# A change to a kernel

A Trainium2 kernel in Tile. Each change is traced through the code before it is run; then its result is given, and at the end why.

## The inputs

From the reference program:

~~~python
D_MODEL = 1024
BATCH = 1
SEQ = 1024
DEPTH = 1
N_META = 16
SSD_HEAD_DIM = 64
SSD_INNER = D_MODEL
SSD_HEADS = SSD_INNER // SSD_HEAD_DIM
SSD_GROUPS = 2
SSD_STATE = 128
SSD_CONV = 4
CHUNK = 128
SB_HEAD_DIM = 64
SB_WIDTH = D_MODEL
SB_HEADS = SB_WIDTH // SB_HEAD_DIM
Q_BLOCK = 128
MIX_WIDTH = SSD_INNER + SB_WIDTH
D_FF = 256 * ((8 * D_MODEL // 3 + 255) // 256)
FFN_CONV = 3
EPS = 1e-6
XBC_WIDTH = SSD_INNER + 2 * SSD_GROUPS * SSD_STATE
OFF_Z = 0
OFF_XBC = OFF_Z + SSD_INNER
OFF_DT = OFF_XBC + XBC_WIDTH
OFF_Q = OFF_DT + SSD_HEADS
OFF_K = OFF_Q + SB_WIDTH
OFF_V = OFF_K + SB_WIDTH
IN_COLS = OFF_V + SB_WIDTH
D_MIX = D_MODEL
NORM_EPS = 1e-6
GLA_HEADS = 4
GLA_DK = 64
GLA_DV = 128
GLA_KW = GLA_HEADS * GLA_DK
GLA_VW = GLA_HEADS * GLA_DV
GLA_GATE_RANK = 16
GLA_TAU = 16.0
GLA_CHUNK = 64
RWKV_HEAD = 64
RWKV_W = D_MIX - GLA_VW
RWKV_HEADS = RWKV_W // RWKV_HEAD
RWKV_DECAY_RANK = 64
RWKV_A_RANK = 64
RWKV_GN_EPS = 64e-5
GLA_IN = sum(GLA_SPLITS)
def setup_inputs(seed=0):
    out = dict(first_inputs(seed))
    for name, value in second_inputs(seed + 1).items():
        if name != "x":
            out[name + "_2"] = value
    return out
def setup_inputs(seed=0):
    import zlib
    import numpy as np
    out = dict(_drawn_inputs(seed))
    spreads = {}
    factors = {'ssd_conv_b': 5.757,
     'ffn_conv_b': 8.0,
     'gla_gate_bias_2': 5.15,
     'gla_norm_w_2': 4.399,
     'rwkv_w_up_2': 5.16,
     'rwkv_a0_2': 6.796,
     'rwkv_k_k_2': 15.944,
     'rwkv_k_a_2': 3.761,
     'rwkv_ln_w_2': 4.801,
     'rwkv_ln_b_2': 22.3}
    for name, (base, spread) in spreads.items():
        noise = np.random.default_rng([zlib.crc32(name.encode()), seed]).standard_normal(out[name].shape)
        drawn = base * np.exp(spread * noise) if base else spread * noise
        out[name] = __import__('jax').numpy.asarray(drawn.astype(out[name].dtype))
    for name, factor in factors.items():
        out[name] = (out[name] * factor).astype(out[name].dtype)
    return out
~~~

## The kernel

This version passes the check below. Parts that the changes do not touch are left out, as marked.

~~~python
from contextlib import ExitStack
import numpy as np
import concourse.bass as bass
import concourse.tile as tile
from concourse import mybir
F32 = mybir.dt.float32
F32R = mybir.dt.float32r
AF = mybir.ActivationFunctionType
ALU = mybir.AluOpType
PSUM = bass.MemoryType.PSUM
D = 1024
SEQ = 1024
META = 16
L = META + SEQ
SKIP = 14
NY = L - SKIP
KD = 8
NT = 9
TW = 114
T0 = 128
GW = 342
FF = 2816
KF = FF // 128
EPS = 1e-6
TOFF = [0] + [T0 + TW * i for i in range(NT - 1)]
TLEN = [T0] + [TW] * (NT - 1)
PIECES = [(0, 356), (356, 342), (698, 342)]
C_XBC, C_DT, C_Q, C_K, C_V = 1024, 2560, 2576, 3600, 4624
VECS = {}
NVEC = 0
def _vec(name, n):
    global NVEC
    VECS[name] = (NVEC, n)
    NVEC += n
for _n, _c in (
    ("mix_pre_g", 8), ("ssd_norm_g", 8), ("sb_norm_g", 8), ("mix_post_g", 8),
    ("ffn_pre_g", 8), ("ffn_post_g", 8), ("norm_w_2", 8), ("final_norm_w_2", 8),
    ("conv_w0", 12), ("conv_w1", 12), ("conv_w2", 12), ("conv_w3", 12), ("conv_b", 12),
    ("ssd_d", 8),
    ("fconv_w0", 22), ("fconv_w1", 22), ("fconv_w2", 22), ("fconv_b", 22),
    ("mu", 13), ("w0", 4), ("a0", 4), ("k_k", 4), ("k_a", 4), ("r_k", 4),
    ("ln_w", 4), ("ln_b", 4), ("gla_b", 2), ("gla_g", 1),
):
    _vec(_n, _c)
W1_TILES = (
    [C_XBC + 1024 + 128 * i for i in range(4)]
    + [c for i in range(8) for c in (C_XBC + 128 * i, 128 * i)]
    + [c for i in range(8) for c in (C_Q + 128 * i, C_K + 128 * i, C_V + 128 * i)]
)
W1_BC = 0
W1_XZ = 4
W1_QKV = 20
L2_GQ, L2_GK, L2_GV, L2_GL, L2_GG, L2_R = 0, 256, 512, 1024, 1040, 1552
W2_TILES = (
    [L2_R + 1536]
    + [L2_R + 512 * j + 128 * i for i in range(4) for j in (1, 0, 2)]
    + [L2_R + 1664 + 128 * i for i in range(4)]
    + [L2_GQ + 128 * i for i in range(2)]
    + [L2_GK + 128 * i for i in range(2)]
    + [L2_GV + 128 * i for i in range(4)]
    + [L2_GG + 128 * i for i in range(4)]
)
class K:
    def __init__(self, ctx, tc, io, dump=None, stop=None):
        self.ctx, self.tc, self.nc, self.io = ctx, tc, tc.nc, io
        self.dump = dump or (lambda *a: None)
        self.stop = stop
        self.uid = 0
    def nm(self, s):
        self.uid += 1
        return f"{s}_{self.uid}"
    def t(self, pool, shape, tag, dt=F32, bufs=None):
        kw = {} if bufs is None else {"bufs": bufs}
        return pool.tile(list(shape), dt, tag=tag, name=self.nm(tag), **kw)
    def ps(self, tag):
        g = "mm" if tag == "mm" else "x"
        return self.pp.tile([128, 512], F32, tag=g, name=self.nm(tag), bufs=3 if g == "mm" else 5)
    def vec(self, name, i):
        return self.V[:, VECS[name][0] + i : VECS[name][0] + i + 1]
    def setup(self):
        ctx, tc, nc = self.ctx, self.tc, self.nc
        self.cp = ctx.enter_context(tc.tile_pool(name="cp", bufs=1))
        self.wp = ctx.enter_context(tc.tile_pool(name="wp", bufs=2))
        self.apool = ctx.enter_context(tc.tile_pool(name="ap", bufs=1))
        self.pp = ctx.enter_context(tc.tile_pool(name="pp", bufs=1, space=PSUM))
        self.dr = ctx.enter_context(tc.tile_pool(name="dr", bufs=1, space=bass.MemoryType.DRAM))
        c = self.cp
        self.V = self.t(c, [128, NVEC], "V")
        nc.sync.dma_start(out=self.V, in_=self.io["vec"])
        self.ident = self.t(c, [128, 128], "ident")
        nc.gpsimd.memset(self.ident, 0.0)
        nc.gpsimd.affine_select(
            out=self.ident, in_=self.ident, compare_op=ALU.not_equal, fill=1.0, base=0,
            pattern=[[-1, 128]], channel_multiplier=1,
        )
        self.ones = self.t(c, [128, 128], "ones")
        nc.vector.memset(self.ones, 1.0)
        self.tri = self.t(c, [128, 128], "tri")
        nc.gpsimd.affine_select(
            out=self.tri, in_=self.ones, compare_op=ALU.is_ge, fill=0.0, base=0,
            pattern=[[1, 128]], channel_multiplier=-1,
        )
    def split(self, hi, lo, src):
        self.nc.scalar.activation(hi, src, AF.Copy)
        self.nc.vector.tensor_tensor(lo, src, hi.bitcast(F32), ALU.subtract)
    def weight(self, src, m=128):
        nc = self.nc
        raw = self.t(self.wp, [128, KD, m], "wraw")
        nc.sync.dma_start(out=raw, in_=src)
        hi = self.t(self.wp, [128, KD, m], "whi", F32R)
        lo = self.t(self.wp, [128, KD, m], "wlo", F32R)
        self.split(hi, lo, raw)
        return hi, lo
    def mm3(self, out, w, xh, xl, cols, first=True, last=True):
        nc = self.nc
        wh, wl = w
        nk = wh.shape[1]
        for k in range(nk):
            nc.tensor.matmul(out, wh[:, k, :], xh[:, k, cols], start=first and k == 0, stop=False)
            nc.tensor.matmul(out, wh[:, k, :], xl[:, k, cols], start=False, stop=False)
            nc.tensor.matmul(out, wl[:, k, :], xh[:, k, cols], start=False, stop=last and k == nk - 1)
    def project_g(self, w, pieces, evac, m=128):
        for i, (off, n) in enumerate(pieces):
            ps = self.ps("mm")
            self.mm3(ps[:m, :n], w, self.ah, self.al, slice(off, off + n))
            evac(i, ps[:m, :n])
            yield
    def project(self, w, pieces, evac, m=128):
        for _ in self.project_g(w, pieces, evac, m):
            pass
    @staticmethod
    def weave(main, fill, rate):
        due = 0.0
        for _ in main:
            due += rate
            while due >= 1.0:
                due -= 1.0
                next(fill, None)
        for _ in fill:
            pass
    def rinv_c(self, pool, acc, nt, w, width, tag="ri_s"):
        nc = self.nc
        ps = self.ps("tr")
        for i in range(nt):
            nc.tensor.matmul(ps[:w, i : i + 1], acc[:, i * w : (i + 1) * w], self.ones[:, 0:1], start=True, stop=True)
        s = self.t(pool, [128, 16], tag)
        v = self.t(self.cp, [128, 16], "ri_v")
        a = self.t(self.cp, [128, 16], "ri_a")
        v, s, a = (x[:w, :nt] for x in (v, s, a))
        nc.vector.tensor_scalar(v, ps[:w, :nt], 1.0 / width, EPS, ALU.mult, ALU.add)
        self.rsqrt(s, v, a)
        return s
    def rinv_b(self, pool, s):
        nc = self.nc
        w, nt = s.shape
        R = self.t(pool, [128, nt * w], "ri_R")
        per = 512 // w
        for j in range(0, nt, per):
            n = min(per, nt - j)
            pr = self.ps("tr")
            for i in range(n):
                nc.tensor.matmul(
                    pr[:, i * w : (i + 1) * w], s[:, j + i : j + i + 1].to_broadcast([w, 128]),
                    self.ident[:w, :w], start=True, stop=True,
                )
            nc.scalar.activation(R[:, j * w : (j + n) * w], pr[:, : n * w], AF.Copy)
        return R
    def rinv(self, pool, acc, nt, w, width):
        return self.rinv_b(pool, self.rinv_c(self.cp, acc, nt, w, width))
    def sumsq(self, pool, acc, src, first):
        nc = self.nc
        if first:
            nc.scalar.activation(acc, src, AF.Square)
        else:
            sq = self.t(pool, list(acc.shape), "sq")
            nc.scalar.activation(sq, src, AF.Square)
            nc.vector.tensor_tensor(acc, acc, sq, ALU.add)
    def acts(self):
        self.ah = self.t(self.apool, [128, KD, L], "ah", F32R)
        self.al = self.t(self.apool, [128, KD, L], "al", F32R)
    def normalise(self, pool, k, src, g, R, n):
        nc = self.nc
        xn = self.t(pool, [128, n], "xn", bufs=2)
        nc.vector.scalar_tensor_tensor(xn, src, g, R, ALU.mult, ALU.mult)
        self.split(self.ah[:, k, :n], self.al[:, k, :n], xn)
    def norm_in(self):
        nc = self.nc
        with self.tc.tile_pool(name="n0", bufs=1) as p:
            xT = self.t(p, [128, KD, L], "xT")
            acc = self.t(p, [128, L], "acc")
            for k in range(KD):
                nc.sync.dma_start(out=xT[:, k, :], in_=self.io["xT"][k])
                self.sumsq(p, acc, xT[:, k, :], k == 0)
            R = self.rinv(p, acc, 10, 104, D)
            self.acts()
            for k in range(KD):
                self.normalise(p, k, xT[:, k, :], self.vec("mix_pre_g", k), R, L)
    def ssd(self):
        nc, tc = self.nc, self.tc
        with ExitStack() as st:
            p1 = st.enter_context(tc.tile_pool(name="s1", bufs=1))
            p = st.enter_context(tc.tile_pool(name="s2", bufs=1))
            ident = self.ident
            dtb = self.t(p1, [16, 1], "dtb")
            nc.sync.dma_start(out=dtb, in_=self.io["dt_bias"])
# ... lines 206 to 212 left out
            def ev_dt(i, ps):
                o, n = PIECES[i]
                nc.scalar.activation(dtf[:, o : o + n], ps, AF.Identity, bias=dtb)
            self.project(wdt, PIECES, ev_dt, m=16)
            dt = self.t(p1, [128, NT, 16], "dt")
            pt = self.ps("tr")
            for c in range(NT):
                nc.tensor.transpose(pt[: TLEN[c], 16 * c : 16 * c + 16], dtf[:, TOFF[c] : TOFF[c] + TLEN[c]], ident[:16, :16])
            xb = self.t(p1, [128, NT, 16], "xb")
            nc.gpsimd.memset(xb, 0.0)
            nc.vector.tensor_copy(xb[:, 0, :], pt[:, 0:16])
            nc.vector.tensor_copy(xb[:TW, 1:, :], pt[:TW, 16 : 16 * NT].rearrange("p (c h) -> p c h", h=16))
            self.softplus(p1, dt, xb, [128, NT, 16])
            self.dump("dt", dt)
            adt = self.t(p1, [128, NT, 16], "adt")
            nc.vector.tensor_tensor(adt, dt, negA[:, None, :].to_broadcast([128, NT, 16]), ALU.mult)
            acs = self.t(p1, [128, NT, 16], "acs")
            nc.gpsimd.memset(acs, 0.0)
            pa = self.ps("tr")
            pe = self.ps("tr")
            for c in range(NT):
# ... lines 234 to 248 left out
                ph = self.ps("tr")
# ... lines 250 to 269 left out
                def ev(i, ps):
                    o, n = PIECES[i]
                    nc.scalar.activation(u[:, 3 + o : 3 + o + n], ps, AF.Copy)
# ... lines 273 to 279 left out
            def bc(g):
                Bf = self.t(p, [128, L], "xf", bufs=2)
                yield from conv_tile(8 + g, Bf)
                C = self.t(p1, [128, L], f"C{g}")
# ... lines 284 to 288 left out
                for cs in ((0,), (1, 2, 3, 4), (5, 6, 7, 8)):
                    pt = self.ps("tr")
                    pc = self.ps("sc")
                    n = TLEN[cs[0]]
                    lo = SKIP if cs[0] == 0 else 0
                    for i, c in enumerate(cs):
                        o = TOFF[c]
                        nc.tensor.transpose(pt[:n, 128 * i : 128 * i + 128], Bf[:, o : o + n], ident)
                        nc.tensor.matmul(pc[:n, TW * i : TW * i + TW], Bf[:, o : o + n], C[:, o + lo : o + n], start=True, stop=True)
                    m = len(cs)
                    nc.scalar.activation(bt[:n, cs[0] : cs[0] + m, :], pt[:n, : 128 * m], AF.Copy)
                    nc.vector.tensor_tensor(
                        cb[:n, cs[0] : cs[0] + m, :], pc[:n, : TW * m].rearrange("p (c l) -> p c l", l=TW),
                        self.tri[:n, None, lo:n].to_broadcast([n, m, TW]), ALU.mult,
                    )
                    yield
                Btok.append(bt)
                CBm.append(cb)
            ssq = self.t(p1, [128, NY], "ssq")
            xz = {}
            def proj_xz(hp):
                xf = self.t(p, [128, L], "xf", bufs=2)
                sz = self.t(p, [128, NY], "sz", bufs=2)
                xz[hp] = xf, sz
                yield from conv_tile(hp, xf)
                wz = self.weight(self.io["w_in"][W1_XZ + 2 * hp + 1])
                yield from self.project_g(
                    wz, [(SKIP + GW * i, GW) for i in range(3)],
                    lambda i, ps: nc.scalar.activation(sz[:, GW * i : GW * i + GW], ps, AF.Silu),
                )
            def process(hp):
                g = hp // 4
                xf, sz = xz[hp]
                xd = self.t(p, [128, NT, 128], "xdt", bufs=1)
                xs = self.t(p, [128, NT, 128], "xds", bufs=1)
                for cs in ((0,), (1, 2, 3, 4), (5, 6, 7, 8)):
                    pt = self.ps("tr")
                    n = TLEN[cs[0]]
                    m = len(cs)
                    for i, c in enumerate(cs):
                        nc.tensor.transpose(pt[:n, 128 * i : 128 * i + 128], xf[:, TOFF[c] : TOFF[c] + n], ident)
                    for dst, src, sc in ((xd, pt[:n, : 128 * m].rearrange("p (c h d) -> p c h d", h=2, d=64), dt),
                                         (xs, None, dec)):
                        dv = dst[:n, cs[0] : cs[0] + m, :].rearrange("p c (h d) -> p c h d", h=2)
                        if src is None:
                            src = xd[:n, cs[0] : cs[0] + m, :].rearrange("p c (h d) -> p c h d", h=2)
                        s4 = sc[:n, cs[0] : cs[0] + m, 2 * hp : 2 * hp + 2, None].to_broadcast([n, m, 2, 64])
                        (nc.vector if dst is xd else nc.gpsimd).tensor_tensor(dv, src, s4, ALU.mult)
                    yield
                prev = self.t(p, [128, NT, 128], "prev", bufs=1)
                for c in range(NT - 1):
                    n = TLEN[c]
                    pst = self.ps("tr")
                    nc.tensor.matmul(pst[:, :128], Btok[g][:n, c, :], xs[:n, c, :], start=True, stop=True)
                    if c == 0:
                        nc.vector.tensor_copy(prev[:, 1, :], pst[:, :128])
                    else:
                        for h in range(2):
                            nc.vector.scalar_tensor_tensor(
                                prev[:, c + 1, 64 * h : 64 * h + 64], prev[:, c, 64 * h : 64 * h + 64],
                                cd[:, c, 2 * hp + h : 2 * hp + h + 1], pst[:, 64 * h : 64 * h + 64], ALU.mult, ALU.add,
                            )
                    if c % 2:
                        yield
                yg = self.t(p, [128, NY], "yg", bufs=2)
                for gi in range(3):
                    py = self.ps("pv")
                    for h in range(2):
                        hh = 2 * hp + h
                        l0 = SKIP + GW * gi
                        pb = self.ps("sc")
                        nc.tensor.matmul(
                            pb[:, :GW], sel[:, hh : hh + 1].to_broadcast([48, 128]), acsT[:, l0 : l0 + GW],
                            start=True, stop=True,
                        )
                        ea = self.t(p, [128, GW], "ea", bufs=2)
                        nc.scalar.activation(ea, pb[:, :GW], AF.Exp)
                        E = self.t(p, [128, GW], "E", bufs=2)
                        for i in range(3):
                            nc.vector.tensor_scalar(
                                E[:, TW * i : TW * i + TW], pb[:, TW * i : TW * i + TW],
                                acs[:, 3 * gi + i, hh : hh + 1], 0.0, ALU.subtract, ALU.min,
                            )
                        nc.scalar.activation(E, E, AF.Exp)
                        nc.vector.tensor_tensor(E, E, CBm[g][:, 3 * gi : 3 * gi + 3, :].rearrange("p c l -> p (c l)"), ALU.mult)
                        nc.vector.tensor_tensor(ea, ea, Cf[g][:, l0 : l0 + GW], ALU.mult)
                        for i in range(3):
                            c = 3 * gi + i
                            n = TLEN[c]
                            o = py[64 * h : 64 * h + 64, TW * i : TW * i + TW]
                            nc.tensor.matmul(o, xd[:n, c, 64 * h : 64 * h + 64], E[:n, TW * i : TW * i + TW], start=True, stop=c == 0)
                            if c:
                                nc.tensor.matmul(o, prev[:, c, 64 * h : 64 * h + 64], ea[:, TW * i : TW * i + TW], start=False, stop=True)
                        yield
                    ys = yg[:, GW * gi : GW * gi + GW]
                    nc.vector.scalar_tensor_tensor(
                        ys, xf[:, SKIP + GW * gi : SKIP + GW * gi + GW], self.vec("ssd_d", hp), py[:, :GW], ALU.mult, ALU.add
                    )
                    nc.vector.tensor_tensor(ys, ys, sz[:, GW * gi : GW * gi + GW], ALU.mult)
                self.sumsq(p, ssq, yg, hp == 0)
                nc.sync.dma_start(out=self.d_yg[hp], in_=yg)
                self.dump(f"yg{hp}", yg)
                yield
            for g in range(2):
                for _ in bc(g):
                    pass
            for _ in proj_xz(0):
                pass
            for hp in range(8):
                self.weave(process(hp), proj_xz(hp + 1) if hp < 7 else iter(()), 6 / 14)
            self.r_ssd = self.rinv_c(self.cp, ssq, NT, TW, D, "r_ssd")
    def attention(self):
        nc, tc = self.nc, self.tc
        with ExitStack() as st:
            p1 = st.enter_context(tc.tile_pool(name="t1", bufs=1))
            p = st.enter_context(tc.tile_pool(name="t2", bufs=1))
            ident = self.ident
            zero = self.t(p1, [128, 1], "zero")
            nc.gpsimd.memset(zero, 0.0)
            ssq = self.t(p1, [128, NY], "ssq")
            qkv = {}
            def proj(hp):
                s2 = {}
                qkv[hp] = s2
                for a, nmx in enumerate("qk"):
                    w = self.weight(self.io["w_in"][W1_QKV + 3 * hp + a])
                    hi = self.t(p, [128, L], nmx + "h", F32R, bufs=2 if nmx == "q" else 1)
                    lo = self.t(p, [128, L], nmx + "l", F32R, bufs=2 if nmx == "k" else 1)
                    def ev(i, ps):
                        o, n = PIECES[i]
                        self.split(hi[:, o : o + n], lo[:, o : o + n], ps)
                    yield from self.project_g(w, PIECES, ev)
                    second = lo if nmx == "q" else hi
                    for b in range(2):
                        s = self.t(p, [128, L], f"s{nmx}{b}", F32R, bufs=2)
                        for half, src in ((0, hi), (1, second)):
                            nc.sync.dma_start(
                                out=s[64 * half : 64 * half + 64, :].bitcast(F32), in_=src[64 * b : 64 * b + 64, :].bitcast(F32)
                            )
                        s2[nmx, b] = s
                    s2[nmx] = hi, lo
                w = self.weight(self.io["w_in"][W1_QKV + 3 * hp + 2])
                vf = self.t(p, [128, L], "vf")
                s2["v"] = vf
                def evv(i, ps):
                    o, n = PIECES[i]
                    nc.scalar.activation(vf[:, o : o + n], ps, AF.Copy)
                yield from self.project_g(w, PIECES, evv)
            def attend(hp):
                s2 = qkv[hp]
                vf = s2["v"]
                v2 = self.t(p, [128, NT, 2, 128], "v2", F32R, bufs=1)
                for cs in ((0,), (1, 2, 3, 4), (5, 6, 7, 8)):
                    pt = self.ps("tr")
                    n, m = TLEN[cs[0]], len(cs)
                    for i, c in enumerate(cs):
                        nc.tensor.transpose(pt[:n, 128 * i : 128 * i + 128], vf[:, TOFF[c] : TOFF[c] + n], ident)
                    src = pt[:n, : 128 * m].rearrange("p (c h d) -> p c h d", h=2, d=64)
                    self.split(v2[:n, cs[0] : cs[0] + m, :, 0:64], v2[:n, cs[0] : cs[0] + m, :, 64:128], src)
                yield
                o = self.t(p, [128, NY], "o", bufs=1)
                for b in range(2):
                    for g in range(3):
                        bts = []
                        for i in range(3 * g, 3 * g + 3):
                            W = T0 + TW * i
                            qc = slice(SKIP + TW * i, SKIP + TW * i + TW)
                            kp = self.t(p, [TW, L + 1], "kp", bufs=3)
                            bt = self.t(p, [TW, W], "bt", bufs=4)
                            nc.gpsimd.memset(kp[:, W : W + 1], 1.0)
                            npc = -(-W // 512)
                            step = -(-W // (2 * npc)) * 2
                            for c0 in range(0, W, step):
                                n = min(step, W - c0)
                                ps = self.ps("sc")
                                kc = slice(c0, c0 + n)
                                nc.tensor.matmul(ps[:TW, :n], s2["q", b][:, qc], s2["k", b][:, kc], start=True, stop=False)
                                nc.tensor.matmul(
                                    ps[:TW, :n], s2["q"][0][64 * b : 64 * b + 64, qc], s2["k"][1][64 * b : 64 * b + 64, kc],
                                    start=False, stop=True,
                                )
                                nc.scalar.activation(kp[:, kc], ps[:TW, :n], AF.Sigmoid, scale=-0.125)
                                nc.scalar.activation(bt[:, kc], ps[:TW, :n], AF.Sigmoid, scale=0.125)
                            dn = TLEN[i]
                            for x, fill in ((kp, 1.0), (bt, 0.0)):
                                nc.gpsimd.affine_select(
                                    out=x[:, W - dn : W], in_=x[:, W - dn : W], compare_op=ALU.is_gt, fill=fill,
                                    base=SKIP if i == 0 else 0, pattern=[[-1, dn]], channel_multiplier=1,
                                )
                            kr = kp[:, :W][:, ::-1]
                            nc.vector.tensor_tensor_scan(kr, kr, zero[:TW].to_broadcast([TW, W]), 1.0, ALU.mult, ALU.max)
                            nc.vector.tensor_tensor(bt, bt, kp[:, 1 : W + 1], ALU.mult)
                            bts.append(bt)
                            yield
                        pv = self.ps("pv")
                        nj = 3 * g + 3
                        for j in range(nj):
                            n = TLEN[j]
                            i0 = max(j, 3 * g) - 3 * g
                            pt = self.ps("tr")
                            for i in range(i0, 3):
                                nc.tensor.transpose(
                                    pt[:n, TW * i : TW * i + TW], bts[i][:, TOFF[j] : TOFF[j] + n], ident[:TW, :TW]
                                )
                            wh = self.t(p, [128, GW], "wh", F32R, bufs=2)
                            wl = self.t(p, [128, GW], "wl", F32R, bufs=2)
                            cs = slice(TW * i0, GW)
                            self.split(wh[:n, cs], wl[:n, cs], pt[:n, cs])
                            nc.tensor.matmul(pv[:, cs], v2[:n, j, b, :], wh[:n, cs], start=j == 0, stop=False)
                            nc.tensor.matmul(pv[:, cs], v2[:n, j, b, :], wl[:n, cs], start=False, stop=j == nj - 1)
                            if j % 3 == 2:
                                yield
                        tmp = self.t(p, [128, GW], "otmp", bufs=2)
                        rows = slice(64 * b, 64 * b + 64)
                        nc.scalar.activation(tmp[rows, :], pv[64:128, :GW], AF.Copy)
                        nc.vector.tensor_tensor(o[rows, GW * g : GW * g + GW], pv[0:64, :GW], tmp[rows, :], ALU.add)
                nc.sync.dma_start(out=self.d_o[hp], in_=o)
                self.dump(f"o{hp}", o)
                if hp == 0:
                    nc.scalar.activation(ssq, o, AF.Square)
                else:
                    sq = self.t(p, [128, L + 1], "kp", bufs=3)
                    nc.scalar.activation(sq[:, :NY], o, AF.Square)
                    nc.vector.tensor_tensor(ssq, ssq, sq[:, :NY], ALU.add)
                yield
            for _ in proj(0):
                pass
            for hp in range(8):
                self.weave(attend(hp), proj(hp + 1) if hp < 7 else iter(()), 9 / 32)
            self.r_sb = self.rinv_c(self.cp, ssq, NT, TW, D, "r_sb")
    def load_act(self, pool, src, n, tag="ld", bufs=2):
        x = self.t(pool, [128, n], tag, bufs=bufs)
        self.nc.sync.dma_start(out=x, in_=src)
        return x
    def residual(self, pool, mix, gname, Rm, res, n, skip, dst, gnext, nt, w):
        nc = self.nc
        acc = self.t(pool, [128, n], "racc")
        for m in range(8):
            x = self.load_act(pool, res(m), n, "res")
            nc.vector.scalar_tensor_tensor(mix[:, m, :], mix[:, m, :], self.vec(gname, m), Rm, ALU.mult, ALU.mult)
            nc.vector.tensor_tensor(mix[:, m, :], mix[:, m, :], x, ALU.add)
            self.sumsq(pool, acc, mix[:, m, :], m == 0)
            nc.sync.dma_start(out=dst[m], in_=mix[:, m, skip:])
        R = self.rinv(pool, acc, nt, w, D)
        self.acts()
        for k in range(KD):
            self.normalise(pool, k, mix[:, k, :], self.vec(gnext, k), R, n)
    def mix(self):
        nc, tc = self.nc, self.tc
        pieces = [(GW * i, GW) for i in range(3)]
        with tc.tile_pool(name="m1", bufs=1) as p:
            mix = self.t(p, [128, 8, NY], "mix")
            ssq = self.t(p, [128, NY], "ssq_mix")
            for half, (src, rc, g) in enumerate(((self.d_yg, self.r_ssd, "ssd_norm_g"), (self.d_o, self.r_sb, "sb_norm_g"))):
                R = self.rinv_b(p, rc)
                self.acts()
                for k in range(KD):
                    x = self.load_act(p, src[k], NY)
                    self.normalise(p, k, x, self.vec(g, k), R, NY)
                for m in range(8):
                    w = self.weight(self.io["w_out"][half, m])
                    def ev(i, ps):
                        d = mix[:, m, GW * i : GW * i + GW]
                        if half == 0:
                            nc.scalar.activation(d, ps, AF.Copy)
                        else:
                            nc.vector.tensor_tensor(d, ps, d, ALU.add)
                    self.project(w, pieces, ev)
                    if half:
                        self.sumsq(p, ssq, mix[:, m, :], m == 0)
            R = self.rinv(p, ssq, NT, TW, D)
            self.residual(p, mix, "mix_post_g", R, lambda m: self.io["xT"][m, :, SKIP:], NY, 2, self.d_h1, "ffn_pre_g", NT, TW)
            self.dump("h1", mix)
    def ffn(self):
        nc, tc = self.nc, self.tc
        p3 = [(GW * i, GW) for i in range(3)]
        p2 = [(512 * i, 512) for i in range(2)]
        off = NY - SEQ
        with ExitStack() as st:
            p = st.enter_context(tc.tile_pool(name="f1", bufs=1))
            f = self.t(p, [128, 8, SEQ], "f")
            ssq = self.t(p, [128, SEQ], "ssq_f")
            chunks = [range(0, 6), range(6, 12), range(12, 17), range(17, 22)]
            with tc.tile_pool(name="f2", bufs=1) as p_:
                for ci, ch in enumerate(chunks):
                    hid = []
                    for m in ch:
                        w = self.weight(self.io["w_up"][m])
                        u = self.t(p_, [128, NY], "gu", bufs=2)
                        self.project(w, p3, lambda i, ps: nc.scalar.activation(u[:, GW * i : GW * i + GW], ps, AF.Copy))
                        a = self.t(p_, [128, SEQ], "ga", bufs=2)
                        nc.scalar.activation(a, u[:, 2:], AF.Identity, scale=self.vec("fconv_w2", m), bias=self.vec("fconv_b", m))
                        for q in range(2):
                            nc.vector.scalar_tensor_tensor(a, u[:, q : q + SEQ], self.vec(f"fconv_w{q}", m), a, ALU.mult, ALU.add)
                        nc.scalar.activation(a, a, AF.Gelu_apprx_tanh)
                        w = self.weight(self.io["w_up"][KF + m])
                        hh = self.t(p_, [128, SEQ], "hh", F32R, bufs=6)
                        hl = self.t(p_, [128, SEQ], "hl", F32R, bufs=6)
                        def ev(i, ps):
                            s = slice(512 * i, 512 * i + 512)
                            nc.vector.tensor_tensor(a[:, s], a[:, s], ps, ALU.mult)
                            self.split(hh[:, s], hl[:, s], a[:, s])
                        self.project(w, [(off + o, n) for o, n in p2], ev)
                        hid.append((hh, hl))
                    nk = len(hid)
                    for m in range(8):
                        raw = self.t(self.wp, [128, nk, 128], "wraw")
                        nc.sync.dma_start(out=raw, in_=self.io["w_down"][m, :, ch[0] : ch[0] + nk, :])
                        wh = self.t(self.wp, [128, nk, 128], "whi", F32R)
                        wl = self.t(self.wp, [128, nk, 128], "wlo", F32R)
                        self.split(wh, wl, raw)
                        for i in range(2):
                            s = slice(512 * i, 512 * i + 512)
                            ps = self.ps("mm")
                            for k, (hh, hl) in enumerate(hid):
                                nc.tensor.matmul(ps, wh[:, k, :], hh[:, s], start=k == 0, stop=False)
                                nc.tensor.matmul(ps, wh[:, k, :], hl[:, s], start=False, stop=False)
                                nc.tensor.matmul(ps, wl[:, k, :], hh[:, s], start=False, stop=k == nk - 1)
                            if ci == 0:
                                nc.scalar.activation(f[:, m, s], ps, AF.Copy)
                            else:
                                nc.vector.tensor_tensor(f[:, m, s], ps, f[:, m, s], ALU.add)
                        if ci == len(chunks) - 1:
                            self.sumsq(p_, ssq, f[:, m, :], m == 0)
            self.dump("f", f)
            pr = st.enter_context(tc.tile_pool(name="f3", bufs=1))
            R = self.rinv(pr, ssq, 8, 128, D)
            self.residual(pr, f, "ffn_post_g", R, lambda m: self.d_h1[m], SEQ, 0, self.d_h2, "norm_w_2", 8, 128)
            self.dump("h2", f)
    def layer2(self):
        nc, tc = self.nc, self.tc
        p2 = [(512 * i, 512) for i in range(2)]
        ident = self.ident
        with ExitStack() as st:
            pc = st.enter_context(tc.tile_pool(name="l2c", bufs=1))
# ... lines 624 to 628 left out
            mu0 = VECS["mu"][0]
            nc.vector.tensor_scalar(omu, self.V[:, mu0 : mu0 + 13], -1.0, 1.0, ALU.mult, ALU.add)
            rst = self.t(pc, [128, 8, 64], "rst")
            nc.gpsimd.memset(rst, 1.0)
# ... lines 633 to 637 left out
            id2 = self.t(pc, [128, 64], "id2")
            nc.gpsimd.tensor_copy(id2[0:64, :], ident[0:64, 0:64])
            nc.gpsimd.tensor_copy(id2[64:128, :], ident[64:128, 64:128])
            msk = self.t(pc, [128, 128], "msk")
            for r in range(2):
                rows = slice(64 * r, 64 * r + 64)
                nc.gpsimd.tensor_copy(msk[rows, 0:64], self.tri[rows, 64 * r : 64 * r + 64])
                nc.gpsimd.tensor_tensor(msk[rows, 64:128], msk[rows, 0:64], id2[rows, :], ALU.subtract)
# ... lines 646 to 648 left out
            with tc.tile_pool(name="rw", bufs=1) as p:
                self.rwkv(p)
                w = self.weight(self.io["w_glr"], 16)
                def evg(i, ps):
                    x = self.t(p, [128, 512], "fill", bufs=2)
                    nc.scalar.activation(x[:16], ps, AF.Copy)
                    nc.sync.dma_start(out=self.d_glr[:, 512 * i : 512 * i + 512], in_=x[:16])
                self.project(w, p2, evg, m=16)
            if self.stop == "rwkv":
                return
            with tc.tile_pool(name="gl", bufs=1) as p:
                self.gla(p)
# ... lines 661 to 667 left out
        with tc.tile_pool(name="fin", bufs=1) as p:
# ... lines 669 to 677 left out
                def ev(i, ps):
                    s = slice(512 * i, 512 * i + 512)
                    nc.vector.tensor_tensor(x3[:, m, s], ps, x[:, s], ALU.add)
                self.project(w, p2, ev)
                self.sumsq(p, acc, x3[:, m, :], m == 0)
            R = self.rinv(p, acc, 8, 128, D)
# ... lines 684 to 687 left out
    def shifted(self, p, ti, mi, tag, bufs=1):
        nc = self.nc
        w = self.weight(self.io["w_in2"][ti])
        u = self.t(p, [128, 1 + SEQ], tag, bufs=bufs)
        nc.gpsimd.memset(u[:, 0:1], 0.0)
        self.project(
            w, [(512 * i, 512) for i in range(2)],
            lambda i, ps: nc.scalar.activation(u[:, 1 + 512 * i : 513 + 512 * i], ps, AF.Copy),
        )
        return u
    def mixed(self, p, u, mi, dst, o, n):
        nc = self.nc
        t = self.t(p, [128, n], "mxt", bufs=2)
        nc.scalar.activation(t, u[:, 1 + o : 1 + o + n], AF.Copy, scale=self.l2["omu"][:, mi : mi + 1])
        src = u[:, o : o + n]
        if len(dst.shape) == 3:
            c = dst.shape[1]
            src = src.rearrange("p (c t) -> p c t", c=c)
            t = t.rearrange("p (c t) -> p c t", c=c)
        nc.vector.scalar_tensor_tensor(dst, src, self.vec("mu", mi), t, ALU.mult, ALU.add)
    def filler(self, p, ti, k, fn=AF.Copy):
        nc = self.nc
        w = self.weight(self.io["w_in2"][ti])
        def ev(i, ps):
            x = self.t(p, [128, 512], "fill", bufs=2)
            nc.scalar.activation(x, ps, fn)
            nc.sync.dma_start(out=self.d_g[k][:, 512 * i : 512 * i + 512], in_=x)
        self.project(w, [(512 * i, 512) for i in range(2)], ev)
    def rwkv(self, p):
# ... lines 717 to 724 left out
        for pr in range(4):
            us = [self.shifted(p, 1 + 3 * pr + j, 0, t) for j, t in enumerate(("uk", "ur", "uv"))]
            M = self.t(p, [128, 64], "M", bufs=2)
            nc.gpsimd.memset(M, 0.0)
            for hf in range(2):
                M = self.rwkv_job(p, pr, hf, wa, us, M)
            for _ in range((2, 3, 4, 7)[pr]):
                self.filler(p, *fill.pop(0))
    def rwkv_job(self, p, pr, hf, wa, us, M):
        nc = self.nc
        L2 = self.l2
        ident, rst, bo, id2, msk, wua = self.ident, L2["rst"], L2["bo"], L2["id2"], L2["msk"], L2["wua"]
        NU, NCH, HT = 16, 8, 512
        T = lambda shape, tag, bufs=1: self.t(p, shape, tag, bufs=bufs)
# ... lines 739 to 745 left out
            ps = self.ps("sc")
# ... lines 747 to 755 left out
        nc.scalar.activation(Di, c3(lw), AF.Exp, scale=-1.0)
        DC = T([128, NCH, 1], "DC", 2)
        nc.gpsimd.tensor_copy(DC, D65[:, :, 64:65])
        RPV = T([128, NCH, 256], "RPV", 2)
        QC = T([128, NCH, 128], "QC")
# ... lines 761 to 764 left out
        sq = T([128, HT], "mxt", 2)
        nc.scalar.activation(sq, k0, AF.Square, scale=self.vec("k_k", pr))
        pn = self.ps("tr")
# ... lines 768 to 772 left out
        pk = self.ps("tr")
# ... lines 774 to 791 left out
        SB = T([128, NU, 128], "SB", 2)
        AB = T([128, NU, 64], "AB")
        PBV = T([128, NU, 128], "PBV")
        for q in range(0, NU, 4):
            ps = self.ps("sc")
# ... lines 797 to 804 left out
        XA = T([128, 32, 32], "XA")
# ... lines 806 to 816 left out
        pbn = self.ps("sc")
# ... lines 818 to 821 left out
            pa = self.ps("tr")
            pb = self.ps("tr")
# ... lines 824 to 831 left out
            ps = self.ps("sc")
# ... lines 833 to 835 left out
        XT = T([128, 8, 32], "XT")
# ... lines 837 to 848 left out
        TT = T([64, NU, 64], "TT")
        TZ = XA[0:64, 0:NU, :]
# ... lines 851 to 857 left out
        ps = self.ps("sc")
# ... lines 859 to 861 left out
        ps = self.ps("sc")
# ... lines 863 to 865 left out
        W = T([64, NU, 64], "W")
        for q in range(0, NU, 8):
            ps = self.ps("sc")
# ... lines 869 to 879 left out
        RG = RPV
        for q in range(0, NCH, 4):
            ps = self.ps("sc")
# ... lines 883 to 888 left out
        Y = T([128, 4, 128], "Y")
        for c in range(NCH):
            Mn = T([128, 64], "M", 2)
            for b in range(2):
                ps = self.ps("sc")
# ... lines 894 to 899 left out
            M = Mn
# ... lines 901 to 911 left out
        pt = self.ps("tr")
# ... lines 913 to 915 left out
        nc.scalar.activation(yf, pt, AF.Identity, scale=self.vec("ln_w", pr), bias=self.vec("ln_b", pr))
# ... lines 917 to 919 left out
    def rsqrt(self, s, v, a):
        nc = self.nc
        nc.scalar.activation(s, v, AF.Sqrt)
        nc.vector.reciprocal(s, s)
        nc.vector.tensor_tensor(a, s, s, ALU.mult)
        nc.vector.tensor_tensor(a, a, v, ALU.mult)
        nc.vector.tensor_scalar(a, a, -0.5, 1.5, ALU.mult, ALU.add)
        nc.vector.tensor_tensor(s, s, a, ALU.mult)
    def gla(self, p):
        nc = self.nc
        L2 = self.l2
        ident, rst, gup = self.ident, L2["rst"], L2["gup"]
        T = lambda shape, tag, bufs=1: self.t(p, shape, tag, bufs=bufs)
        glr = T([16, SEQ], "glr")
        nc.sync.dma_start(out=glr, in_=self.d_glr)
        def proj(ti, tag, fn=AF.Copy, bufs=2):
            return self.load_act(p, self.d_g[ti - 17], SEQ, tag, bufs)
        for pr in range(2):
# ... lines 938 to 941 left out
                ps = self.ps("sc")
# ... lines 943 to 977 left out
                    pt = self.ps("tr")
# ... lines 979 to 984 left out
                    pt = self.ps("tr")
# ... lines 986 to 989 left out
            S = T([128, 16, 128], "S")
# ... lines 991 to 994 left out
                    ps = self.ps("tr" if b else "sc")
# ... lines 996 to 999 left out
            ST = T([128, 16, 64], "ST")
            for b in range(2):
# ... lines 1002 to 1004 left out
                    ps = self.ps("sc")
# ... lines 1006 to 1012 left out
                    po = self.ps("pv")
# ... lines 1014 to 1021 left out
                R = self.rinv(p, sq, 8, 128, 128)
# ... lines 1023 to 1028 left out
    def softplus(self, pool, out, x, shape):
        nc = self.nc
        e = self.t(pool, shape, "sp_e")
        u = self.t(pool, shape, "sp_u")
        nc.scalar.activation(e, x, AF.Abs)
        nc.scalar.activation(e, e, AF.Exp, scale=-1.0)
        nc.vector.tensor_scalar(u, e, 1.0, None, ALU.add)
        nc.vector.scalar_tensor_tensor(e, u, 1.0, e, ALU.subtract, ALU.subtract)
        nc.scalar.activation(u, u, AF.Ln)
        nc.vector.tensor_tensor(u, u, e, ALU.subtract)
        nc.vector.scalar_tensor_tensor(out, x, 0.0, u, ALU.max, ALU.add)
# ... lines 1040 to 1059 left out
def tiles_of(w, cols):
    k = w.shape[0] // 128
    return np.ascontiguousarray(
        np.stack([w[:, c : c + 128].reshape(k, 128, 128).transpose(1, 0, 2) for c in cols])
    )
def cols_of(v):
    return v.reshape(-1, 128).T
# ... lines 1067 to 1106 left out
def build(arrays, make_dump=None, stop=None):
    import concourse.bacc as bacc
    nc = bacc.Bacc("TRN2", target_bir_lowering=False, num_devices=1)
    io = {n: nc.dram_tensor("in_" + n, list(v.shape), F32, kind="ExternalInput").ap() for n, v in arrays.items()}
    io["out"] = nc.dram_tensor("out_0", [KD, 128, SEQ], F32, kind="ExternalOutput").ap()
    with tile.TileContext(nc, schedule_with_timeline_sim=True) as tc, ExitStack() as ctx:
        k = K(ctx, tc, io, dump=make_dump(nc, tc) if make_dump else None, stop=stop)
        k.run()
    return nc
def kernel(**inputs):
    from concourse.bass_utils import run_bass_kernel_spmd
    arrays = host({n: np.asarray(v) for n, v in inputs.items()})
    nc = build(arrays)
    r = run_bass_kernel_spmd(nc, [{"in_" + n: v for n, v in arrays.items()}], core_ids=[0])
    o = np.asarray(r.results[0]["out_0"])
    return np.ascontiguousarray(o.reshape(D, SEQ).T)[None]
~~~

## The check

Each version is built for the chip and then run in the instruction-level simulator with its race detector on. The run must end, and the outputs must be finite and agree with the reference within bounds. A version can fail by a data race, a semaphore race, a deadlock, NaN or inf, wrong values, a read of memory that it has not written, or a refusal by the build. The simulator fills memory that was never written with NaN and refuses most reads of bytes that still belong to an earlier tile. Tile gives a tile its slot at its first write; tiles of one tag take their slots in the order in which the code first writes them, while other ready work may be reordered; a deadlock over slots is found when the kernel is built.

## Change 1, to the kernel above

~~~diff
--- before.py
+++ after.py
@@ -74,7 +74,7 @@
         return pool.tile(list(shape), dt, tag=tag, name=self.nm(tag), **kw)
     def ps(self, tag):
         g = "mm" if tag == "mm" else "x"
-        return self.pp.tile([128, 512], F32, tag=g, name=self.nm(tag), bufs=3 if g == "mm" else 5)
+        return self.pp.tile([128, 512], F32, tag=g, name=self.nm(tag), bufs=2 if g == "mm" else 6)
     def vec(self, name, i):
         return self.V[:, VECS[name][0] + i : VECS[name][0] + i + 1]
     def setup(self):
@@ -447,74 +447,90 @@
                     self.split(v2[:n, cs[0] : cs[0] + m, :, 0:64], v2[:n, cs[0] : cs[0] + m, :, 64:128], src)
                 yield
                 o = self.t(p, [128, NY], "o", bufs=1)
-                for b in range(2):
-                    for g in range(3):
-                        bts = []
-                        for i in range(3 * g, 3 * g + 3):
-                            W = T0 + TW * i
-                            qc = slice(SKIP + TW * i, SKIP + TW * i + TW)
-                            kp = self.t(p, [TW, L + 1], "kp", bufs=3)
-                            bt = self.t(p, [TW, W], "bt", bufs=4)
+                units = [(b, g, q) for g in range(3) for q in range(g, -1, -1) for b in range(2)]
+                held, pvs, carry = {}, {}, {}
+                def soft(u):
+                    b, g, q = u
+                    bts = []
+                    for i in range(3 * g, 3 * g + 3):
+                        j1 = min(i, 3 * q + 2)
+                        c0 = TOFF[3 * q]
+                        W = TOFF[j1] + TLEN[j1] - c0
+                        qc = slice(SKIP + TW * i, SKIP + TW * i + TW)
+                        kc = slice(c0, c0 + W)
+                        kp = self.t(p, [TW, 357], "kp", bufs=6)
+                        bt = self.t(p, [TW, 356], "bt", bufs=9)
+                        if q == g:
                             nc.gpsimd.memset(kp[:, W : W + 1], 1.0)
-                            npc = -(-W // 512)
-                            step = -(-W // (2 * npc)) * 2
-                            for c0 in range(0, W, step):
-                                n = min(step, W - c0)
-                                ps = self.ps("sc")
-                                kc = slice(c0, c0 + n)
-                                nc.tensor.matmul(ps[:TW, :n], s2["q", b][:, qc], s2["k", b][:, kc], start=True, stop=False)
-                                nc.tensor.matmul(
-                                    ps[:TW, :n], s2["q"][0][64 * b : 64 * b + 64, qc], s2["k"][1][64 * b : 64 * b + 64, kc],
-                                    start=False, stop=True,
-                                )
-                                nc.scalar.activation(kp[:, kc], ps[:TW, :n], AF.Sigmoid, scale=-0.125)
-                                nc.scalar.activation(bt[:, kc], ps[:TW, :n], AF.Sigmoid, scale=0.125)
+                        else:
+                            nc.vector.tensor_copy(kp[:, W : W + 1], carry[b, i][:, 0:1])
+                        ps = self.ps("sc")
+                        nc.tensor.matmul(ps[:TW, :W], s2["q", b][:, qc], s2["k", b][:, kc], start=True, stop=False)
+                        nc.tensor.matmul(
+                            ps[:TW, :W], s2["q"][0][64 * b : 64 * b + 64, qc], s2["k"][1][64 * b : 64 * b + 64, kc],
+                            start=False, stop=True,
+                        )
+                        nc.scalar.activation(kp[:, :W], ps[:TW, :W], AF.Sigmoid, scale=-0.125)
+                        nc.scalar.activation(bt[:, :W], ps[:TW, :W], AF.Sigmoid, scale=0.125)
+                        if q == g:
                             dn = TLEN[i]
                             for x, fill in ((kp, 1.0), (bt, 0.0)):
                                 nc.gpsimd.affine_select(
                                     out=x[:, W - dn : W], in_=x[:, W - dn : W], compare_op=ALU.is_gt, fill=fill,
                                     base=SKIP if i == 0 else 0, pattern=[[-1, dn]], channel_multiplier=1,
                                 )
-                            kr = kp[:, :W][:, ::-1]
-                            nc.vector.tensor_tensor_scan(kr, kr, zero[:TW].to_broadcast([TW, W]), 1.0, ALU.mult, ALU.max)
-                            nc.vector.tensor_tensor(bt, bt, kp[:, 1 : W + 1], ALU.mult)
-                            bts.append(bt)
-                            yield
-                        pv = self.ps("pv")
-                        nj = 3 * g + 3
-                        for j in range(nj):
-                            n = TLEN[j]
-                            i0 = max(j, 3 * g) - 3 * g
-                            pt = self.ps("tr")
-                            for i in range(i0, 3):
-                                nc.tensor.transpose(
-                                    pt[:n, TW * i : TW * i + TW], bts[i][:, TOFF[j] : TOFF[j] + n], ident[:TW, :TW]
-                                )
-                            wh = self.t(p, [128, GW], "wh", F32R, bufs=2)
-                            wl = self.t(p, [128, GW], "wl", F32R, bufs=2)
-                            cs = slice(TW * i0, GW)
-                            self.split(wh[:n, cs], wl[:n, cs], pt[:n, cs])
-                            nc.tensor.matmul(pv[:, cs], v2[:n, j, b, :], wh[:n, cs], start=j == 0, stop=False)
-                            nc.tensor.matmul(pv[:, cs], v2[:n, j, b, :], wl[:n, cs], start=False, stop=j == nj - 1)
-                            if j % 3 == 2:
-                                yield
+                        kr = kp[:, :W][:, ::-1]
+                        nc.vector.tensor_tensor_scan(
+                            kr, kr, zero[:TW].to_broadcast([TW, W]), kp[:, W : W + 1], ALU.mult, ALU.max
+                        )
+                        nc.vector.tensor_tensor(bt[:, :W], bt[:, :W], kp[:, 1 : W + 1], ALU.mult)
+                        carry[b, i] = kp
+                        bts.append(bt)
+                        yield
+                    held[u] = bts
+                def value(u):
+                    b, g, q = u
+                    bts = held.pop(u)
+                    if q == g:
+                        pvs[b] = self.ps("pv")
+                    pv = pvs[b]
+                    for j in range(3 * q + 2, 3 * q - 1, -1) if q < g else range(3 * q, 3 * q + 3):
+                        n = TLEN[j]
+                        i0 = max(j, 3 * g) - 3 * g
+                        pt = self.ps("tr")
+                        kc = slice(TOFF[j] - TOFF[3 * q], TOFF[j] - TOFF[3 * q] + n)
+                        for i in range(i0, 3):
+                            nc.tensor.transpose(pt[:n, TW * i : TW * i + TW], bts[i][:, kc], ident[:TW, :TW])
+                        wh = self.t(p, [128, GW], "wh", F32R, bufs=3)
+                        wl = self.t(p, [128, GW], "wl", F32R, bufs=3)
+                        cs = slice(TW * i0, GW)
+                        self.split(wh[:n, cs], wl[:n, cs], pt[:n, cs])
+                        last = q == 0 and j == (0 if g else 2)
+                        nc.tensor.matmul(pv[:, cs], v2[:n, j, b, :], wh[:n, cs], start=j == 3 * g, stop=False)
+                        nc.tensor.matmul(pv[:, cs], v2[:n, j, b, :], wl[:n, cs], start=False, stop=last)
+                        yield
+                    if q == 0:
                         tmp = self.t(p, [128, GW], "otmp", bufs=2)
                         rows = slice(64 * b, 64 * b + 64)
                         nc.scalar.activation(tmp[rows, :], pv[64:128, :GW], AF.Copy)
                         nc.vector.tensor_tensor(o[rows, GW * g : GW * g + GW], pv[0:64, :GW], tmp[rows, :], ALU.add)
+                for n, u in enumerate(units):
+                    yield from soft(u)
+                    if n:
+                        yield from value(units[n - 1])
+                yield from value(units[-1])
                 nc.sync.dma_start(out=self.d_o[hp], in_=o)
                 self.dump(f"o{hp}", o)
                 if hp == 0:
                     nc.scalar.activation(ssq, o, AF.Square)
                 else:
-                    sq = self.t(p, [128, L + 1], "kp", bufs=3)
-                    nc.scalar.activation(sq[:, :NY], o, AF.Square)
-                    nc.vector.tensor_tensor(ssq, ssq, sq[:, :NY], ALU.add)
+                    nc.scalar.activation(o, o, AF.Square)
+                    nc.vector.tensor_tensor(ssq, ssq, o, ALU.add)
                 yield
             for _ in proj(0):
                 pass
             for hp in range(8):
-                self.weave(attend(hp), proj(hp + 1) if hp < 7 else iter(()), 9 / 32)
+                self.weave(attend(hp), proj(hp + 1) if hp < 7 else iter(()), 9 / 74)
             self.r_sb = self.rinv_c(self.cp, ssq, NT, TW, D, "r_sb")
     def load_act(self, pool, src, n, tag="ld", bufs=2):
         x = self.t(pool, [128, n], tag, bufs=bufs)
~~~

### Trace

1. Hunks, in the diff's order.
 - `ps`: tag "mm" goes from 3 to 2 buffers and tag "x" from 5 to 6. One buffer is one PSUM bank.
 - `attend`: the loops over b and g become `units` of (b, g, q). `soft(u)` makes kp and bt per key block q. Tag "kp" becomes [TW, 357] with 6 bufs, and "bt" becomes [TW, 356] with 9. `carry` keeps kp tiles between blocks.
 - The scan's initial value becomes the operand `kp[:, W : W + 1]`.
 - `value(u)`: `pvs[b]` accumulates over several q, "wh" and "wl" go to 3 bufs, and `start` and `stop` have new conditions.
 - A driver loop runs `soft` one unit ahead of `value`.
 - The sum of squares is taken in place on `o`, without a kp tile.
 - The weave rate goes from 9/32 to 9/74.

2. PSUM banks. 2 + 6 = 8 tiles of [128, 512] fp32, 2 KiB per partition each, so all 8 banks are used as before. Does a printed user of "mm" need three at once? `project_g` finishes one matmul group and its evacuation per piece, and `ffn` takes one per i. Two suffice for progress. Users of either tag in the omitted lines cannot be checked.

3. SBUF. kp was 3·1041·4 = 12492 bytes and is now 6·357·4 = 8568. bt was 4·1040·4 = 16640 and is now 9·356·4 = 12816. wh and wl each gain 1368. The sum falls by about 5 KB, so space closes.

4. Shapes in `soft`. With TOFF = 0, 128, 242, 356, 470, 584, 698, 812, 926:
 - (0,0,0): i=0, W=128; i=1, W=242; i=2, W=356. `kp[:, W : W + 1]` then reaches column 356 of 357.
 - (0,1,1): c0=356; W=114, 228, 342.
 - (0,1,0): j1=min(i,2)=2, c0=0, W=356 for each of i=3, 4, 5.
 - (1,2,0), the last: W=356 three times.
 All widths are even and below 512, so one bank holds each. The columns fit.

5. Scan. Reversed, `kr` covers columns 0 to W−1 and its initial value is column W. That column is outside the output, and it is written by the memset for q==g or by the copy for q<g. After the scan, column 0 holds the product over the whole block and everything to its right, which is the factor the block to the left needs. `carry[b, i][:, 0:1]` reads exactly that. The multiply with `kp[:, 1 : W + 1]` matches the old shifted product, so the arithmetic is right.

6. Accumulation flags in `value`. For g=2, b=0: q=2 runs j=6, 7, 8, and j=6 has i0=0, so `start` covers all 342 columns. j=7 and j=8 write columns 114 and 228 onward without `start`. Then q=1 runs j=5, 4, 3 and q=0 runs j=2, 1, 0, with i0=0 and `stop` at j=0. For g=0, `last` is at j=2. One `start` occurs per pv, and each pv has its own bank, so clearing the bits over the bank (the Trainium skill's PSUM page) hits no other open group.

7. Slots of "x". During g=2 two pv tiles stay open while sc and tr tiles come and go. Is this a slot cycle? The old pv already lived across eight later tr tiles with five buffers, so slots are taken as they become free, not in rotation. Two held leaves four; each sc tile is freed by its two Sigmoids and each tr tile by `split`. pv 0 of one g ends in `value((0, g, 0))`, before the next g opens its own. This does not jam by itself.

8. Slots of "bt". `soft` of unit n holds three while unit n−1's three wait for `value`; at most six are needed, with nine present. Closed.

9. Slots of "kp". How many kp tiles are live at once? The unit order is (0,0,0), (1,0,0), (0,1,1), (1,1,1), (0,1,0), and so on.
 - g=0: six tiles. No later unit reads them through `carry`, because g=1 begins at q==g for i=3 to 5 with the memset. Each is free after its `tensor_tensor` into bt.
 - (0,1,1): three tiles, kept as `carry[0,3]`, `carry[0,4]`, `carry[0,5]`. They are read again by the copy in (0,1,0).
 - (1,1,1): three tiles, kept as `carry[1,3]`, `carry[1,4]`, `carry[1,5]`, read again in (1,1,0).
 All six slots are now held by tiles with a read still to come.

10. Next is (0,1,0) with i=3. `kp = self.t(p, [TW, 357], "kp", bufs=6)` asks for a seventh tile, and its first write is `nc.vector.tensor_copy(kp[:, W : W + 1], carry[b, i][:, 0:1])`. This instruction reads `carry[0,3]` and writes the new kp.
 - The new kp needs a slot before the copy can run.
 - The slot of `carry[0,3]` is released only after all its accessors, the copy among them.
 - The slots of `carry[0,4]` and `carry[0,5]` wait for copies into the eighth and ninth kp tiles, which are first written after the seventh.
 - The slots of `carry[1,3]` to `carry[1,5]` wait for copies in (1,1,0), into the tenth to twelfth.

11. Can a reordering break the ring? The Sigmoid into `kp[:, :W]` could come ahead of the copy, as it does not depend on `carry`. It too writes the seventh kp and needs the same slot. Tiles of one tag are first written in code order, so no later kp can pass it. Rebinding `carry[b, i] = kp` happens after the copy is traced and does not remove its read. The old `sq` use of tag "kp" is gone, and the g=0 tiles have already given up their slots. Nothing frees a seventh slot.

12. Would `weave` change that? It interleaves only `proj(hp + 1)`, which has no kp tile. The cycle already stands in hp=0, on every schedule.

13. Remaining places, briefly. The yields of `attend` are 1 + 36 + 36 + 1 = 74, agreeing with 9/74. The in-place Square of `o` after the DMA out is a write-after-read dependency that is tracked. In `value`, kc for q=1, j=5 is 228 to 342, inside the 342 columns of bt that were written.

14. Weighing. The values, flags, widths and space come out right. The only fault is the slot ring on "kp": six carried tiles fill six slots, and the copy that would release one needs a seventh. It does not depend on timing, and it is met while slots are assigned at build time. The forecast is a deadlock found by the build.

Verdict before the run: it deadlocks (chance of passing: 4 in 100).

### Result

The version deadlocked.

~~~text
DeadlockException: Deadlock detected!
Tile kp_655_4214 (needed by I-4216, InstTensorCopy from kernel.py::466) is waiting for a slot of tag 'kp' of pool 't2' (bufs=6); all of that tag's slots are held by kp_615_4044, kp_618_4058, kp_621_4072, kp_635_4117, kp_639_4158, kp_642_4172.
Tile sc_680_4312 (needed by I-4313, InstMatmult from kernel.py::468) is waiting for a slot of tag 'x' of pool 'pp' (bufs=6); all of that tag's slots are held by pv_645_4186, pv_665_4271, sc_657_4217, sc_660_4227, sc_663_4237, sc_677_4302.
Tile whi_1042_5823 (needed by I-5825, InstActivation from kernel.py::104) is waiting for a slot of tag 'whi' of pool 'wp' (bufs=2); all of that tag's slots are held by whi_866_5095, whi_953_5452.
Tile wraw_1212_6546 (needed by I-6547, InstDMACopy from kernel.py::109) is waiting for a slot of tag 'wraw' of pool 'wp' (bufs=2); all of that tag's slots are held by wraw_1041_5821, wraw_1125_6189.
Tile qh_868_5099 (needed by I-5126, InstActivation from kernel.py::104) is waiting for a slot of tag 'qh' of pool 't2' (bufs=2); all of that tag's slots are held by qh_551_3605, qh_608_4004.
Tile mm_924_5339 (needed by I-5340, InstMatmult from kernel.py::119) is waiting for a slot of tag 'mm' of pool 'pp' (bufs=2); all of that tag's slots are held by mm_870_5101, mm_898_5226.
If the tiles on a line above must be live at the same time, raise bufs= for their tag or give some of them another tag.
  line 1135, in kernel: nc = build(arrays)
  line 1128, in build: with tile.TileContext(nc, schedule_with_timeline_sim=True) as tc, ExitStack() as ctx:
~~~

## Trying a fix

Step 10 found it: kp_655 is the seventh "kp" tile, needed by the copy at line 466, and kp_615 to kp_642 are the six carried ones. The "x" line follows: sc_657, sc_660 and sc_663 await Sigmoids. One repair is to give "kp" slots beyond six.

~~~diff
--- before.py
+++ after.py
@@ -459,5 +459,5 @@
                         qc = slice(SKIP + TW * i, SKIP + TW * i + TW)
                         kc = slice(c0, c0 + W)
-                        kp = self.t(p, [TW, 357], "kp", bufs=6)
+                        kp = self.t(p, [TW, 357], "kp", bufs=9)
                         bt = self.t(p, [TW, 356], "bt", bufs=9)
                         if q == g:
~~~

Each carried kp is read last by the copy into the sixth tile after it, so seven slots break the ring; nine hold both carried sets and a whole new unit. The tag grows by 3·1428 = 4284 bytes to 12852, but kp, bt, wh and wl together still need less than before the change. The remaining risk is a fault hidden behind the build failure, such as the scan's operand as initial value; the "x" slots then drain in code order. Chance of passing: 88 in 100.

The patched version passed the check.

The pass confirms that "kp" slots were the fault and that the scan's operand and the "x" slots hid no failure in this check; the patched version was not run on a chip. The patch cures the fault, adds no order and gives up only 4284 bytes. It keeps every other part of the change. That seven slots would break the ring follows from the code but was not run. The "x" slots do not drain in code order, as the forecast had it: pv_645 is first written before sc_657 and is freed after it. The first writes of a tag keep code order; the releases need not.

## Why change 1 failed

A tile's slot is released only after all its accessors. A copy that is the last reader of one tile and makes the first write of another of the same tag therefore needs a free slot while it still holds its source. The message shows the case: the copy I-4216 waits for a slot for kp_655 while its source, kp_615, is among the six holders.

The kernel before change 1 had no `carry`: each kp was finished with after its own product into bt, so its three slots could not form such a ring.

On a chip. The build stops while the instructions are being ordered, so no program exists and nothing reaches a chip.

The trace in hindsight. Steps 9 to 11 decided it, and the message confirms the six holders and the blocked copy.

Per partition, with six kp slots, kp falls 3924 bytes and bt 3824, while wh and wl add 2·1368 = 2736, so the net fall is 5012 bytes. With nine kp slots the patched version still falls by 5012 − 4284 = 728 bytes.

Step 2 could not check the users of "mm" and "x" in the omitted lines; the pass settles for the build that 2 and 6 buffers suffice for them.

To carry over. When a loop is reordered so that tiles of one tag are carried to a later iteration, count the tiles with a read still to come that cannot run before the next tile of that tag is first written, either because the read writes that tile or because it waits for a later tile of the tag. The tag needs at least one slot more than that count: an instruction that reads the old tile and writes the new one cannot run, and so cannot release the old tile's slot, until the new tile has a slot. A read that can run earlier does not count.
